# A change to a kernel

A Trainium2 kernel in Tile. Each change is traced through the code before it is run; then its result is given, and at the end why.

## The inputs

From the reference program:

~~~python
D_MODEL = 1024
BATCH = 1
SEQ = 128
DEPTH = 2
DEC_BATCH = 1
DEC_SEQ = 512
PAST_LEN = 128
GRID_W = 64
ROPE_BASE = 10000.0
EPS = 1e-6
Q_BLOCK = 128
H_A = 4
DK_A = 64
DV_A = 128
GATE_RANK = 16
GATE_TAU = 16.0
CHUNK = 64
W_A = H_A * DV_A
H_B = 8
Q_RANK = 384
KV_RANK = 256
NOPE_B = 64
ROPE_B = 32
V_B = 64
QK_B = NOPE_B + ROPE_B
W_B = H_B * V_B
H_C = 4
D_C = 64
W_C = H_C * 2 * D_C
D_FF = 4 * D_MODEL
N_BRANCH = 3
IN_WIDTHS = (H_A * DK_A, H_A * DK_A, W_A, W_A, 2 * GATE_RANK, Q_RANK, KV_RANK, ROPE_B, H_C * 2 * D_C, H_C * 2 * D_C, W_C, N_BRANCH * D_MODEL)
IN_COLS = sum(IN_WIDTHS)
kernel_name = 'hybrid_gla_mla_diff_prefix_dit_step'
~~~

The reference program's inputs, by name, type and shape:

~~~text
x_prompt: float32 [1, 128, 1024]
x_sample: float32 [1, 512, 1024]
state_gla: float32 [1, 2, 2, 4, 64, 128]
cache_mla_ckv: float32 [1, 2, 128, 256]
cache_mla_krope: float32 [1, 2, 128, 32]
cache_diff_k: float32 [1, 2, 128, 4, 2, 64]
cache_diff_v: float32 [1, 2, 128, 4, 128]
c: float32 [1, 1024]
c_ctx: float32 [1024]
w_mod: float32 [2, 1024, 6144]
b_mod: float32 [2, 6144]
g_norm1: float32 [2, 1024]
g_norm2: float32 [2, 1024]
w_in: float32 [2, 1024, 6848]
w_gla_a2: float32 [2, 2, 16, 256]
b_gla_a: float32 [2, 2, 256]
g_gla_out: float32 [2, 128]
g_mla_qa: float32 [2, 384]
g_mla_kva: float32 [2, 256]
w_mla_uq: float32 [2, 384, 768]
w_mla_uk: float32 [2, 256, 512]
w_mla_uv: float32 [2, 256, 512]
g_mla_q: float32 [2, 96]
g_mla_k: float32 [2, 96]
g_diff_q: float32 [2, 64]
g_diff_k: float32 [2, 64]
lam_qk: float32 [2, 4, 64]
g_diff_sub: float32 [2, 128]
w_o_gla: float32 [2, 512, 1024]
w_o_mla: float32 [2, 512, 1024]
w_o_diff: float32 [2, 512, 1024]
w_out: float32 [2, 1024, 1024]
w_mlp1: float32 [2, 1024, 4096]
w_mlp2: float32 [2, 4096, 1024]
~~~

## The kernel

This version passes the check below. Parts that the changes do not touch are left out, as marked.

~~~python
import math
from contextlib import ExitStack, contextmanager
import numpy as np
import concourse.bacc as bacc
import concourse.bass as bass
import concourse.tile as tile
from concourse import mybir
from concourse.bass_utils import run_bass_kernel_spmd
F32 = mybir.dt.float32
F32R = mybir.dt.float32r
I32 = mybir.dt.int32
U8 = mybir.dt.uint8
# ... lines 13 to 15 left out
PSUM = bass.MemoryType.PSUM
DRAM = bass.MemoryType.DRAM
D = 1024
DEPTH = 2
# ... lines 20 to 28 left out
TAGS = {
    "wraw": ("w", 2), "whi": ("w", 3), "wlo": ("w", 3), "xraw": ("w2", 1), "xhi": ("w2", 3), "xlo": ("w2", 3), "hh": ("h", 8), "hl": ("h", 8),
    "sm_m": ("small", 4), "sm_b": ("small", 4), "sm_s0": ("small", 4), "sm_s1": ("small", 4), "sm_r": ("small", 4),
    "rowb": ("tab", 1), "tabmq": ("tab", 1), "tabmk": ("tab", 1), "lampr": ("tab", 1),
    "krn": ("tab", 1), "aan": ("tab", 1), "krg": ("tab", 1), "krc": ("tab", 1), "sskr": ("tab", 1),
    "nlam": ("tab", 1), "ghalf": ("tab", 1), "gsub": ("tab", 1), "gqk": ("tab", 1),
    "x": ("x", 8), "sqacc": ("nrm", 1), "sqt": ("nrm", 2), "nt": ("nrm", 3),
    "ya": ("gla", 2), "yb": ("yb", 2), "yc": ("dif", 4), "pd0": ("dif", 4), "pd1": ("dif", 2), "gth": ("gth", 3),
    "qdn": ("lat", 5), "kvn": ("lat", 5), "junk": ("lat", 1), "ckvc": ("lat", 1), "latp": ("lat", 2),
    "latq": ("latT", 6), "latk": ("latT", 4),
    "gla_q": ("gla", 1), "gla_k": ("gla", 1), "gla_es": ("gla", 1), "gla_p": ("gla", 10), "gla_v": ("gla", 5),
    "wa2": ("gla", 1), "aT": ("gla", 2), "gla_t0": ("gla", 2), "gla_t1": ("gla", 2),
    "gla_t2": ("gla", 2), "gla_A": ("gla", 2), "gla_o": ("gla", 2),
    **{f"gla_z{h}": ("gla", 1) for h in LEVELS},
    "mla_sq": ("mla", 1), "mla_v": ("mla", 6), "mla_kn": ("mla", 6), "mla_qn": ("mla", 5),
    "mla_pp": ("mla", 2), "mla_qh": ("mla", 2), "mla_ql": ("mla", 2), "mla_kh": ("mla", 2), "mla_kl": ("mla", 2),
    "pt": ("att", 4), "mla_th": ("mla", 2), "mla_tl": ("mla", 2), "mla_tmp": ("mla", 1), "mla_tmp2": ("mla", 1),
    "rt1_32": ("tab", 1), "rt2_32": ("tab", 1), "rt1_64": ("dif", 1), "rt2_64": ("dif", 1),
    "tabdq": ("dif", 1), "tabdk": ("dif", 1), "df_q": ("dif", 5), "df_k": ("dfr", 5), "df_v": ("dif", 10),
    "df_sq": ("dif", 1), "df_qh": ("dif", 2), "df_ql": ("dif", 2), "df_kh": ("dif", 2), "df_kl": ("dif", 2),
    "df_kc": ("dif", 2), "df_vc": ("dif", 2), "df_at": ("dif", 3), "df_pp0": ("dif", 1), "df_pp1": ("dif", 1),
    "df_atp": ("dif", 2), "df_ysq": ("dif", 1), "df_yn": ("dif", 2),
# ... lines 51 to 57 stand in the diff
        self.nc, self.tc, self.a = nc, tc, a
    def S(self, shape, dt, name):
# ... lines 60 to 68 stand in the diff
        self.turn += 1
        raw = self.S(shape, F32, c + "raw")
        nc.sync.dma_start(raw, src)
        hi = self.S(shape, F32R, c + "hi")
        lo = self.S(shape, F32R, c + "lo")
        nc.scalar.copy(hi, raw)
        eng = nc.gpsimd if WP[self.phase][self.turn % 2] else nc.vector
        eng.tensor_tensor(lo, raw, hi.bitcast(F32), op=ALU.subtract)
        return hi, lo
    def mm3(self, out, wh, wl, xh, xl, first, last):
        mm = self.nc.tensor.matmul
        mm(out, wh, xh, start=first, stop=False)
        mm(out, wh, xl, start=False, stop=False)
        mm(out, wl, xh, start=False, stop=last)
    def gemm(self, out, ws, hs, c0, c1):
        n = len(hs)
        for k in range(n):
            (wh, wl), (xh, xl) = ws[k], hs[k]
            self.mm3(out, wh, wl, xh[:, c0:c1], xl[:, c0:c1], k == 0, k == n - 1)
    def gemm_nat(self, out, ws, hs, t0):
        n = len(hs)
# ... lines 90 to 92 left out
    def rsqrt(self, out, ss, inv_n, n):
        nc = self.nc
        v = self.S([128, n], F32, f"rq_v{n}")
        nc.vector.tensor_scalar(v, ss, inv_n, EPS, op0=ALU.mult, op1=ALU.add)
        t = self.S([128, n], F32, f"rq_t{n}")
        nc.vector.tensor_scalar(t.bitcast(I32), v.bitcast(I32), 1, None, op0=ALU.logical_shift_right)
        nc.vector.tensor_scalar(out.bitcast(I32), t.bitcast(I32), -1.0, float(0x5F3759DF), op0=ALU.mult, op1=ALU.add)
        for _ in range(3):
            nc.vector.tensor_tensor(t, out, out, op=ALU.mult)
            nc.vector.scalar_tensor_tensor(t, t, -0.5, v, op0=ALU.mult, op1=ALU.mult)
            nc.vector.scalar_tensor_tensor(out, t, 1.5, out, op0=ALU.add, op1=ALU.mult)
# ... lines 104 to 107 left out
    def fill(self, n):
        while n > 0 and self.fillq:
            if next(self.fillq[0], self) is self:
# ... lines 111 to 117 left out
    def consts(self):
        nc, a = self.nc, self.a
        C = lambda shape, name, dt=F32: self.cst.tile(list(shape), dt, name=name)
        self.ident = C([128, 128], "ident")
        nc.sync.dma_start(self.ident, a["ident"])
# ... lines 123 to 128 left out
        self.modv = [C([128, 48, 2], f"modv{l}") for l in range(DEPTH)]
        self.moda = [C([128, 48, 2], f"moda{l}") for l in range(DEPTH)]
    def consts2(self):
        nc, a = self.nc, self.a
        C = lambda shape, name, dt=F32: self.cst.tile(list(shape), dt, name=name)
        self.tri = C([128, 128], "tri")
        nc.sync.dma_start(self.tri, a["tri"])
        self.mask = C([128, len(LEVELS), 128], "mask", U8)
        for i in range(len(LEVELS)):
            m = self.S([128, 128], F32, "maskf")
            nc.sync.dma_start(m, a["mask"][:, i])
            nc.vector.tensor_copy(self.mask[:, i], m)
        self.rope = C([128, 4, 192], "rope")
        nc.sync.dma_start(self.rope, a["rope"])
    def cond(self):
        nc = self.nc
        self.csil = self.cst.tile([128, 16], F32, name="csil")
        nc.sync.dma_start(self.csil, self.a["cond"])
        th = self.S([128, 16], F32, "cth")
        nc.scalar.activation(th, self.csil, AF.Tanh, scale=0.5)
# ... lines 149 to 158 stand in the diff
        nc.sync.dma_start(w, self.a["wmod"][l, i])
# ... lines 160 to 166 stand in the diff
    def mod_first(self):
        nc = self.nc
        for b, i0 in enumerate((8, 0, 12, 4)):
            p = self.P([128, 512], "g")
            for j in range(2):
                w = self.S([128, 4, 512], F32, "mraw")
                nc.sync.dma_start(w, self.a["wmods"][b, j])
                for k in range(4):
                    nc.tensor.matmul(p[0:2], self.csil[:, j * 4 + k::8], w[:, k],
                                     start=(j + k == 0), stop=(j + k == 4))
            row = self.S([2, 512], F32, "mrow")
            nc.scalar.copy(row, p[0:2])
            p = self.P([128, 4, 2], "g")
            for i in range(4):
                nc.tensor.transpose(p[:, i], row[:, i * 128:i * 128 + 128], self.ident[0:2, 0:2])
            nc.vector.tensor_copy(self.modv[0][:, i0:i0 + 4], p)
            self.mod_fin(0, i0, 4)
    def mod_fin(self, l, i0, n):
        nc = self.nc
        kind = i0 // 8
        sl = slice(i0, i0 + n)
        nc.vector.tensor_tensor(
            self.moda[l][:, sl], self.modv[l][:, sl],
            self.bmod[:, l, sl].unsqueeze(2).to_broadcast([128, n, 2]), op=ALU.add)
        if kind in (1, 4):
            g0 = (0 if kind == 1 else 8) + i0 % 8
            nc.vector.scalar_tensor_tensor(
                self.moda[l][:, sl], self.moda[l][:, sl], 1.0,
                self.vec[:, l, g0:g0 + n].unsqueeze(2).to_broadcast([128, n, 2]), op0=ALU.add, op1=ALU.mult)
# ... lines 196 to 204 left out
    def stat_add(self, x, half):
# ... lines 206 to 213 left out
        nc.vector.tensor_tensor(self.sq[:, c0:c1], self.sq[:, c0:c1], t[:, :c1 - c0], op=ALU.add)
# ... lines 215 to 220 left out
    def norm_scale(self, half):
# ... lines 222 to 225 left out
        st = bc[:, 384:384 + nt]
        for i in range(nt):
            nc.tensor.matmul(st[:, i:i + 1], self.sq[:, c0 + i * 128:c0 + i * 128 + 128], self.one)
        r = self.S([128, nt], F32, f"nr{nt}")
        self.rsqrt(r, st, 1.0 / D, nt)
        for i in range(nt):
            nc.tensor.matmul(bc[:, i * 128:i * 128 + 128], r[:, i:i + 1].to_broadcast([128, 128]), self.ident)
    def norm_apply(self, l, which, xs, half, ks):
# ... lines 234 to 237 left out
        for k in ks:
            t = self.S([128, 384], F32, "nt")
            for p0, p1, s in PARTS[half]:
# ... lines 241 to 245 left out
                nc.vector.scalar_tensor_tensor(
                    self.h[k][1][:, p0:p1], tp, sh, self.h[k][0][:, p0:p1].bitcast(F32), op0=ALU.add, op1=ALU.subtract)
    def tables(self, l):
        nc = self.nc
        row = self.S([128, ROW], F32, "rowb")
        nc.sync.dma_start(row, self.a["row"][l:l + 1].to_broadcast([128, ROW]))
        self.row = row
        self.tab = {}
# ... lines 254 to 258 left out
        nc.vector.tensor_reduce(out=ls, in_=pr, axis=AX.X, op=ALU.add)
# ... lines 260 to 262 left out
        nc.vector.scalar_tensor_tensor(
            self.nlam, ls[:, 1:2], -lam_init, ls[:, 0:1], op0=ALU.add, op1=ALU.subtract)
        self.lam_init = lam_init
    def rope_tables(self, which):
        nc = self.nc
        for nm, g0, n, o in which:
            cs = self.S([128, 4, 2, n], F32, f"tab{nm}")
            g = self.row[:, g0:g0 + n]
            nc.gpsimd.tensor_tensor(
                cs[:, :, 0], self.rope[:, :, o:o + n], g.unsqueeze(1).to_broadcast([128, 4, n]), op=ALU.mult)
            q = n // 4
            gs = g.rearrange("p (a b c) -> p a b c", a=2, b=2)
            for tt in range(4):
                sv = self.rope[:, tt, o + n:o + 2 * n].rearrange("p (a b c) -> p a b c", a=2, b=2)
                dv = cs[:, tt, 1].rearrange("p (a b c) -> p a b c", a=2, b=2)
                for b in range(2):
                    nc.gpsimd.tensor_tensor(dv[:, :, b], sv[:, :, b], gs[:, :, 1 - b], op=ALU.mult)
            self.tab[nm] = cs
    def rotate(self, out, x, tab, tt, grp, n, eng):
        cs = self.tab[tab]
        q = n // 4
        t1 = self.S([128, grp, n], F32, f"rt1_{n}")
        t2 = self.S([128, grp, n], F32, f"rt2_{n}")
        eng.tensor_tensor(t1, x, cs[:, tt, 0].unsqueeze(1).to_broadcast([128, grp, n]), op=ALU.mult)
        for b in range(2):
            for hf in range(2):
                i0 = hf * 2 * q + (1 - b) * q
                o0 = hf * 2 * q + b * q
                eng.tensor_tensor(
                    t2[:, :, o0:o0 + q], x[:, :, i0:i0 + q],
                    cs[:, tt, 1, o0:o0 + q].unsqueeze(1).to_broadcast([128, grp, q]), op=ALU.mult)
        eng.tensor_tensor(out, t1, t2, op=ALU.add)
    def proj_tail(self, l, h):
        nc = self.nc
        w = [self.load_w(self.a["wn2"][l, j], [128, 4, 192]) for j in range(2)]
        ws = [(w[k // 4][0][:, k % 4], w[k // 4][1][:, k % 4]) for k in range(8)]
        self.krn = self.S([128, 5, 32], F32, "krn")
# ... lines 300 to 318 stand in the diff
    def gla_gates(self, l):
        nc = self.nc
        wa = self.S([33, 512], F32, "wa2")
        nc.sync.dma_start(wa, self.a["wa2"][l])
        e = self.S([128, 5, 512], F32, "gla_es")
        m = [self.S([128, 512], F32, "gla_p") for t in range(5)]
        for tt in range(5):
            pt = self.P([128, 512], "gt")
            nc.tensor.transpose(pt[0:33, 0:128], self.aan[:, tt], self.ident)
            at = self.S([33, 128], F32, "aT")
            nc.vector.tensor_copy(at, pt[0:33, 0:128])
            z = self.P([128, 512], "gt")
            nc.tensor.matmul(z, at, wa)
            nc.vector.tensor_scalar(m[tt], z, 0.0, None, op0=ALU.min)
            nc.vector.scalar_tensor_tensor(e[:, tt], m[tt], 2.0, z, op0=ALU.mult, op1=ALU.subtract)
            nc.scalar.activation(e[:, tt], e[:, tt], AF.Exp)
        nc.scalar.activation(e, e, AF.Ln, bias=1.0)
        for tt in range(5):
            nc.vector.tensor_tensor(m[tt], m[tt], e[:, tt], op=ALU.subtract)
        self.g = m
# ... lines 339 to 342 left out
        for hd in range(4):
# ... lines 344 to 352 left out
    def gla_r(self, l, h, js):
        nc = self.nc
        for j in js:
            w = self.load_w(self.a["wfm"][l, 4 + j], [128, 8, 128])
            ws = [(w[0][:, k], w[1][:, k]) for k in range(8)]
            for c0, c1 in HALVES:
# ... lines 359 to 362 left out
                nc.scalar.activation(t[:, :n], p[:, :n], AF.Tanh, scale=0.5)
                nc.vector.scalar_tensor_tensor(t[:, :n], t[:, :n], 1.0, p[:, :n], op0=ALU.add, op1=ALU.mult)
                nc.sync.dma_start(self.yr[:, j, c0:c1], t[:, :n])
                yield
    def gla_prefix(self, l):
        nc = self.nc
        self.PI, self.PF = [], []
        for c in range(5):
            p = self.P([128, 4, 128], "gt")
            for hd in range(4):
                nc.tensor.matmul(p[:, hd], self.g[c][:, hd * 128:hd * 128 + 128], self.tri)
            pi = self.S([128, 4, 128], F32, "gla_p")
            pf = self.S([128, 4, 128], F32, "gla_p")
            nc.scalar.copy(pi, p)
            nc.gpsimd.memset(pf[64:128, :, 0:1], 0.0)
            nc.vector.tensor_copy(pf[0:64], p[0:64])
            nc.scalar.copy(pf[64:128, :, 1:128], p[64:128, :, 0:127])
            self.PI.append(pi)
            self.PF.append(pf)
    def gla_state(self, l):
        nc = self.nc
        st = self.S([128, 4, 4, 128], F32, "gla_es")
# ... lines 385 to 392 stand in the diff
            ek = self.S([128, 4, 128], F32, "gla_t0")
            nc.gpsimd.tensor_tensor(ek[0:64], tot[0:64].to_broadcast([64, 4, 128]), pf[0:64], op=ALU.subtract)
            nc.scalar.activation(ek[0:64], ek[0:64], AF.Exp)
            nc.scalar.activation(ek[64:128], pf[64:128], AF.Exp)
            nc.vector.tensor_tensor(ek, ek, self.kd[:, :, c * 128:c * 128 + 128], op=ALU.mult)
            p = self.P([128, 4, 128], "gt")
            for hd in range(4):
                nc.tensor.transpose(p[:, hd], ek[:, hd], self.ident)
            kn = self.S([128, 4, 128], F32, "gla_t1")
            nc.scalar.copy(kn, p)
            p = self.P([128, 4, 128], "go")
            for hd in range(4):
                nc.tensor.matmul(p[:, hd], kn[:, hd], self.v[c][:, hd * 128:hd * 128 + 128])
            ds[c] = p
            if c == 4:
# ... lines 408 to 420 stand in the diff
        pi, pf = self.PI[c], self.PF[c]
        q, k = self.qd[:, :, cs], self.kd[:, :, cs]
        A = self.S([128, 4, 128], F32, "gla_A")
        def lv(ap, h):
            return ap.rearrange("p a (n u h) -> p a n u h", u=2, h=h)
        for li, h in enumerate(LEVELS + (1,)):
            n = 64 // h
            dt = self.S([128, 4, 128], F32, "gla_t0")
            mid = lv(pi, h)[:, :, :, 0, h - 1:h].to_broadcast([128, 4, n, h])
            d5, f5 = lv(dt, h), lv(pf, h)
            for hd in range(1):
                nc.gpsimd.tensor_tensor(d5[:, :, :, 1], f5[:, :, :, 1], mid, op=ALU.subtract)
                nc.gpsimd.tensor_tensor(d5[:, :, :, 0], mid, f5[:, :, :, 0], op=ALU.subtract)
            nc.scalar.activation(dt, dt, AF.Exp)
            kt = self.S([128, 4, 128], F32, "gla_t1")
            qt = self.qz[h] if h > 1 else self.S([128, 4, 128], F32, "gla_t2")
            k5, q5 = lv(kt, h), lv(qt, h)
            ki, qi = lv(k, h), lv(q, h)
            for r, u in ((0, 1), (64, 0)):
                rs = slice(r, r + 64)
# ... lines 441 to 447 left out
            p = self.P([128, 4, 128], "go")
# ... lines 449 to 452 left out
            else:
                nc.vector.copy_predicated(A, self.mask[:, li - 1].unsqueeze(1).to_broadcast([128, 4, 128]), p)
        if c < 4:
            ei = self.S([128, 4, 128], F32, "gla_t0")
            nc.gpsimd.tensor_tensor(
                ei[64:128], pi[64:128, :, 127:128].to_broadcast([64, 4, 128]), pf[64:128], op=ALU.subtract)
# ... lines 459 to 461 left out
        o = self.P([128, 4, 128], "go")
        for hd in range(4):
            nc.tensor.matmul(o[:, hd], A[:, hd], self.v[c][:, hd * 128:hd * 128 + 128], start=True, stop=(c == 4))
            if c < 4:
                nc.tensor.matmul(o[:, hd], ei[:, hd], self.st[c][:, hd], start=False, stop=True)
# ... lines 467 to 469 left out
        nc.vector.tensor_reduce(out=ss, in_=sq, axis=AX.X, op=ALU.add)
# ... lines 471 to 473 left out
        nc.vector.tensor_tensor(on, o, r.unsqueeze(2).to_broadcast([128, 4, 128]), op=ALU.mult)
        p = self.P([128, 4, 128], "gt")
        for hd in range(4):
            nc.tensor.transpose(p[:, hd], on[:, hd], self.ident)
        y = self.S([128, 4, 128], F32, "ya")
        nc.sync.dma_start(y, self.yr[:, :, cs])
        nc.vector.scalar_tensor_tensor(y, p, self.ghalf, y, op0=ALU.mult, op1=ALU.mult)
# ... lines 481 to 493 left out
    def mla_down(self, l, h):
        self.qdn = [self.S([128, 384], F32, "qdn") for t in range(5)]
        self.kvn = [self.S([128, 256], F32, "kvn") for t in range(5)]
        gens = [self.proj_tail(l, h), self.proj_nat(l, 2, h, self.kvn),
                self.proj_nat(l, 3, h, [q[:, 0:256] for q in self.qdn])]
# ... lines 499 to 503 left out
    def mla_latent(self, l):
        nc = self.nc
        ss = self.S([128, 3, 5], F32, "mla_ss")
        for tt in range(5):
            for i, (src, n) in enumerate(((self.qdn[tt], 384), (self.kvn[tt], 256), (self.krn[:, tt], 32))):
                j = self.S([128, 384], F32, "junk")
# ... lines 510 to 516 left out
        for tt in range(5):
# ... lines 518 to 522 left out
        for i in range(5):
# ... lines 524 to 530 left out
            for tt in range(4):
                nc.tensor.transpose(p[:, tt], src[tt][:, f * 128:f * 128 + 128], self.ident)
# ... lines 533 to 537 left out
            nc.tensor.transpose(p[:, 0], src[4][:, f * 128:f * 128 + 128], self.ident)
# ... lines 539 to 545 left out
            if isq:
                self.qdT.append((hi, lo))
            else:
                self.ckvT.append((hi, lo))
                nc.sync.dma_start(self.a["o_ckv"][l, :, f], f32)
        self.krg = self.S([128, 6, 32], F32, "krg")
        krc = self.S([128, 32], F32, "krc")
        nc.sync.dma_start(krc, self.a["krc"][l])
        j = self.S([128, 384], F32, "junk")
        nc.scalar.activation(j[:, :32], krc, AF.Square, accum_out=self.sskr[:, 4:5])
        gk = self.row[:, 160:192]
        for tt in range(4):
# ... lines 558 to 560 left out
    def mla_keys(self, l, grp):
# ... lines 562 to 572 left out
        for kt in range(6):
# ... lines 574 to 579 left out
            nc.vector.tensor_reduce(out=ssk[:, kt], in_=sq[:, :, 0:64], axis=AX.X, op=ALU.add)
            nc.vector.tensor_scalar(ssk[:, kt], ssk[:, kt], self.sskr[:, kt:kt + 1], None, op0=ALU.add)
            kn.append(k)
            yield
        self.rsqrt(rk.rearrange("p a b -> p (a b)"), ssk.rearrange("p a b -> p (a b)"), 1.0 / 96, 24)
        for kt in range(6):
            k = kn[kt]
            nc.vector.tensor_tensor(
                k[:, :, 0:64], k[:, :, 0:64],
                rk[:, kt].unsqueeze(2).to_broadcast([128, 4, 64]), op=ALU.mult)
            nc.gpsimd.tensor_tensor(
                k[:, :, 64:96], self.krg[:, kt:kt + 1].to_broadcast([128, 4, 32]),
                rk[:, kt].unsqueeze(2).to_broadcast([128, 4, 32]), op=ALU.mult)
        for tt in range(5):
# ... lines 594 to 599 left out
            nc.vector.tensor_reduce(out=ssq[:, tt], in_=sq, axis=AX.X, op=ALU.add)
            if tt < 4:
                self.rotate(q[:, :, 64:96], q[:, :, 64:96], "mq", tt, 4, 32, nc.vector)
            else:
                nc.vector.tensor_tensor(
                    q[:, :, 64:96], q[:, :, 64:96],
                    self.row[:, 128:160].unsqueeze(1).to_broadcast([128, 4, 32]), op=ALU.mult)
            qn.append(q)
# ... lines 608 to 610 left out
    def mla_values(self, l, grp):
# ... lines 612 to 615 left out
        for kt in range(6):
# ... lines 617 to 623 left out
            self.vv.append(v)
    def softmax(self, sc, rq, out, tag):
        nc = self.nc
        nm = self.S([128, 1], F32, f"sm_m")
        ax = AX.XY if len(sc.shape) == 3 else AX.X
        nc.vector.tensor_reduce(out=nm, in_=sc, axis=ax, op=ALU.max, negate=True)
# ... lines 630 to 632 left out
        nc.scalar.activation(out, sc, AF.Exp, bias=b, scale=rq, accum_out=s)
        return s
    def mla_stack(self, grp, hd):
        nc, gqk = self.nc, self.gqk
        qn, kn, rq = self.up[grp]
        p = self.P([128, 512], "t")
        for tt in range(4):
            nc.tensor.transpose(p[0:96, tt * 128:tt * 128 + 128], qn[tt][:, hd], self.ident)
# ... lines 641 to 646 left out
        for tt in range(4):
            nc.tensor.transpose(p[0:96, tt * 128:tt * 128 + 128], kn[tt][:, hd], self.ident)
# ... lines 649 to 653 left out
        for i, src in enumerate((kn[4], kn[5], qn[4])):
            nc.tensor.transpose(p[0:96, i * 128:i * 128 + 128], src[:, hd], self.ident)
# ... lines 656 to 661 left out
    def mla_scores(self, grp, hd, qp, stk):
# ... lines 663 to 666 left out
        for qt in (2 * qp, 2 * qp + 1):
            cs = slice(qt * 128, qt * 128 + 128)
            sc = self.P([128, 2, 512], "sc")
            for j in range(2):
                ks = slice(j * 320, j * 320 + 320)
                self.mm3(sc[:, j, 0:320], qh[:, cs], ql[:, cs], kh[:, ks], kl[:, ks], True, True)
            pt = self.S([128, T], F32, "pt")
            s = self.softmax(sc[:, :, 0:320], rq[:, qt, hd:hd + 1], pt.rearrange("p (a b) -> p a b", a=2), 0)
# ... lines 675 to 677 left out
            pts.append(pt)
        return pts
    def mla_values_dot(self, hd, qp, pts, pv):
# ... lines 681 to 683 left out
        for k0 in (0, 2, 4):
            nk = min(2, 5 - k0)
            p = self.P([128, 512], "t")
            for i in range(nk):
                for j in range(2):
                    nc.tensor.transpose(
                        p[:, i * 256 + j * 128:i * 256 + j * 128 + 128],
                        pts[j][:, (k0 + i) * 128:(k0 + i) * 128 + 128], self.ident)
# ... lines 692 to 701 left out
    def mla_prompt(self, grp, hd, stk, pp):
        nc = self.nc
        qh, ql, kh, kl = stk
        sc = self.P([128, 512], "t")
        self.mm3(sc[:, 0:128], qh[:, 512:640], ql[:, 512:640], kh[:, 640:768], kl[:, 640:768], True, True)
        s = self.softmax(sc[:, 0:128], self.up[grp][2][:, 4, hd:hd + 1], pp, 0)
# ... lines 708 to 710 left out
    def mla_prompt_dot(self, pr, pp, yb, o):
        nc = self.nc
        p = self.P([128, 512], "t")
        for e in range(2):
            nc.tensor.transpose(p[:, e * 128:e * 128 + 128], pp[:, e], self.ident)
# ... lines 716 to 725 left out
        for e in range(2):
# ... lines 727 to 730 left out
            nc.vector.tensor_tensor(
                yb[main:main + 64, 512:640], pv[main:main + 64, cs], tmp[main:main + 64], op=ALU.add)
        nc.sync.dma_start(self.yd[1][:, o], yb)
    def mla_attend(self, l):
# ... lines 735 to 739 left out
        for i, (g, hd, qp) in enumerate(steps):
# ... lines 741 to 756 left out
                self.mla_prompt_dot(*later)
                later = None
            if g == 0 and hd >= 2:
                for _ in range(4):
                    next(ups, None)
            else:
                self.fill(FM)
            if qp == 1:
                main, oth = (0, 64) if hd % 2 == 0 else (64, 0)
                tmp = self.S([128, 512], F32, "mla_tmp")
                nc.scalar.copy(tmp[main:main + 64], pv[oth:oth + 64])
                nc.vector.tensor_tensor(
                    yb[main:main + 64, 0:512], pv[main:main + 64], tmp[main:main + 64], op=ALU.add)
                if hd % 2:
                    later = (hd // 2, pp, yb, g * 2 + hd // 2)
                if hd % 2 and ((g, hd) == (0, 3) or i + 1 == len(steps)):
                    self.mla_prompt_dot(*later)
                    later = None
                if (g, hd) == (0, 3):
                    self.mla_values(l, 1)
# ... lines 777 to 783 stand in the diff
        tab, g0 = (("dq", 0), ("dk", 64))[i]
        ss = self.S([128, 5, 4], F32, "df_ss")
        for tt in range(5):
            sq = self.S([128, 4, 64], F32, "df_sq")
            x4 = x[tt].rearrange("p (a b) -> p a b", a=4)
            nc.gpsimd.tensor_tensor(sq, x4, x4, op=ALU.mult)
            nc.vector.tensor_reduce(out=ss[:, tt], in_=sq, axis=AX.X, op=ALU.add)
        r = self.S([128, 5, 4], F32, "df_r")
        self.rsqrt(r.rearrange("p b c -> p (b c)"), ss.rearrange("p b c -> p (b c)"), 1.0 / 64, 20)
        for tt in range(5):
            x4 = x[tt].rearrange("p (a b) -> p a b", a=4)
            if tt < 4:
                self.rotate(x4, x4, tab, tt, 4, 64, nc.vector if i == 0 else nc.gpsimd)
            else:
                nc.vector.tensor_tensor(
                    x4, x4, self.row[:, g0:g0 + 64].unsqueeze(1).to_broadcast([128, 4, 64]), op=ALU.mult)
            if i == 1:
                nc.vector.tensor_tensor(
                    x4, x4, r[:, tt].unsqueeze(2).to_broadcast([128, 4, 64]), op=ALU.mult)
        if i == 1:
            nc.sync.dma_start(self.a["o_dk"][l, :, ch * 256:ch * 256 + 256], x[4])
# ... lines 805 to 807 left out
        self.rqd[ch] = rq
    def diff_heads(self, q, k, hd, kc):
# ... lines 810 to 815 left out
        for x, hi, lo in ((q, qh, ql), (k, kh, kl)):
            p = self.P([128, 512], "t")
            for tt in range(4):
                nc.tensor.transpose(p[:, tt * 128:tt * 128 + 128], x[tt][:, cs], self.ident)
            self.split(p, 512, hi[:, 0:512], lo[:, 0:512])
        p = self.P([128, 512], "t")
        nc.tensor.transpose(p[:, 0:128], q[4][:, cs], self.ident)
        nc.tensor.transpose(p[:, 128:256], k[4][:, cs], self.ident)
# ... lines 824 to 827 left out
    def diff_scores(self, hd, qp, stk, rq, s0):
        qh, ql, kh, kl = stk
        As = []
        for qt in (2 * qp, 2 * qp + 1):
            cs = slice(qt * 128, qt * 128 + 128)
            ps_, ss_ = [], []
            for c in range(2):
                rs = slice(c * 64, c * 64 + 64)
                sc = self.P([128, 2, 512], "sc")
                for j in range(2):
                    kk = slice(j * 320, j * 320 + 320)
                    self.mm3(sc[:, j, 0:320], qh[rs, cs], ql[rs, cs], kh[rs, kk], kl[rs, kk], True, True)
                pt = self.S([128, T], F32, f"pd{c}")
                ss_.append(self.softmax(sc[:, :, 0:320], rq[:, qt, hd * 2 + c:hd * 2 + c + 1],
                                        pt.rearrange("p (a b) -> p a b", a=2), c))
                ps_.append(pt)
            self.diff_mix(ps_[0], ps_[1], ss_, s0[:, qt:qt + 1])
            As.append(ps_[0])
        return As
    def diff_dot(self, hd, qp, As, vs, py):
# ... lines 848 to 850 left out
        for k0 in (0, 2, 4):
            nk = min(2, 5 - k0)
            p = self.P([128, 512], "t")
            for i in range(nk):
                for j in range(2):
                    nc.tensor.transpose(
                        p[:, i * 256 + j * 128:i * 256 + j * 128 + 128],
                        As[j][:, (k0 + i) * 128:(k0 + i) * 128 + 128], self.ident)
# ... lines 859 to 865 left out
    def diff_prompt(self, hd, stk, rq, s0):
# ... lines 867 to 869 left out
        for c in range(2):
            rs = slice(c * 64, c * 64 + 64)
            cs = slice(c * 256, c * 256 + 128)
            sc = self.P([128, 512], "t")
            self.mm3(sc[:, 0:128], qh[rs, 512:640], ql[rs, 512:640], kh[rs, 640:768], kl[rs, 640:768], True, True)
            pt = self.S([128, 128], F32, f"df_pp{c}")
            ss_.append(self.softmax(sc[:, 0:128], rq[:, 4, hd * 2 + c:hd * 2 + c + 1], pt, c))
            pps.append(pt)
        self.diff_mix(pps[0], pps[1], ss_, s0)
        p = self.P([128, 512], "t")
        nc.tensor.transpose(p[:, 0:128], pps[0], self.ident)
# ... lines 881 to 889 left out
    def diff_attend(self, l, h):
        nc = self.nc
        steps = [(ch, hd, qp) for ch in range(2) for hd in range(2) for qp in range(2)]
        kcs, vcs, stk, s0, pts = {}, {}, {}, {}, {}
        def load(ch):
            kcs[ch] = self.S([128, 2, 128], F32, "df_kc")
            nc.sync.dma_start(kcs[ch], self.a["kdc"][l, :, ch * 2:ch * 2 + 2])
            vcs[ch] = self.S([128, 256], F32, "df_vc")
            nc.sync.dma_start(vcs[ch], self.a["vdc"][l, :, ch * 256:ch * 256 + 256])
        def head(ch, hd):
            stk[ch, hd] = self.diff_heads(self.raw[ch, 0], self.raw[ch, 1], hd, kcs[ch])
            s0[ch, hd] = self.S([128, 4], F32, "df_s0")
        def scores(ch, hd, qp):
            return self.diff_scores(hd, qp, stk[ch, hd], self.rqd[ch], s0[ch, hd])
# ... lines 904 to 908 left out
        def store(ch, yc):
            for e in range(2):
                nc.sync.dma_start(self.yd[2][:, ch * 2 + e], yc[e])
        for i, (ch, hd, qp) in enumerate(steps):
# ... lines 913 to 920 left out
            v = self.raw[ch, 2]
# ... lines 922 to 925 left out
            if qp == 0:
                py = self.P([128, 4, 128], "y")
                ats.append(self.diff_prompt(hd, stk[ch, hd], self.rqd[ch], s_p[:, hd:hd + 1]))
            self.diff_dot(hd, qp, pts.pop(i), v[0:4] + [vcs[ch]], py)
            if ch == 0:
                for _ in range(5):
                    next(nxt, None)
            self.fill(FD[ch])
# ... lines 934 to 936 left out
            if qp == 1:
                later.append(self.diff_out(l, py, s0[ch, hd], 4, [yc[hd]]))
            if hd == 1 and qp == 1:
# ... lines 940 to 942 left out
                later.append(self.diff_out(l, yp, s_p, 2, yc))
                later.append(lambda ch=ch, yc=yc: store(ch, yc))
# ... lines 945 to 947 left out
    def diff_mix(self, p0, p1, ss_, s0):
# ... lines 949 to 953 left out
        nc.vector.scalar_tensor_tensor(p0, p1, rt, p0, op0=ALU.mult, op1=ALU.add)
    def diff_out(self, l, py, s0, n, out):
# ... lines 956 to 963 left out
        nc.vector.tensor_reduce(out=ss, in_=sq[:, :n], axis=AX.X, op=ALU.add)
# ... lines 965 to 969 left out
        nc.vector.tensor_tensor(yn[:, :n], yn[:, :n], r.unsqueeze(2).to_broadcast([128, n, 128]), op=ALU.mult)
        def tail():
            p = self.P([128, 512], "t")
            for i in range(n):
                nc.tensor.transpose(p[:, i * 128:i * 128 + 128], yn[:, i], self.ident)
# ... lines 975 to 980 left out
    def gates(self, l, b, m, h):
# ... lines 982 to 984 left out
        for c0, c1 in HALVES:
            p = self.P([128, 512], "g")
            self.gemm(p[:, :c1 - c0], ws, h, c0, c1)
            res.append(p)
        return res
    def gates_early(self, l, b, h, ms):
        nc = self.nc
        for m in ms:
            self.early.add((b, m))
            w = self.load_w(self.a["wfm"][l, 8 + b * 8 + m], [128, 8, 128])
            ws = [(w[0][:, k], w[1][:, k]) for k in range(8)]
            for c0, c1 in HALVES:
# ... lines 997 to 1000 left out
                nc.scalar.activation(t[:, :n], p[:, :n], AF.Tanh, scale=0.5)
# ... lines 1002 to 1004 left out
    def merge(self, l, b, h):
        nc = self.nc
        ys = []
        for j in range(4):
# ... lines 1009 to 1013 left out
            ys.append((yh, yl))
        outs = []
# ... lines 1016 to 1018 left out
        for m in range(8):
# ... lines 1020 to 1025 left out
            else:
                for p, (c0, c1) in zip(self.gates(l, b, m, h), HALVES):
                    nc.scalar.activation(t[:, c0:c1], p[:, :c1 - c0], AF.Tanh, scale=0.5)
            if b == 2:
                mh = self.S([128, T], F32R, "mh")
                ml = self.S([128, T], F32R, "ml")
                outs.append((mh, ml))
            for i, (c0, c1) in enumerate(HALVES):
# ... lines 1034 to 1036 left out
                nc.vector.scalar_tensor_tensor(t[:, c0:c1], t[:, c0:c1], 1.0, p[:, :n], op0=ALU.add, op1=ALU.mult)
                if b:
                    nc.gpsimd.tensor_tensor(mg[m][:, c0:c1], mg[m][:, c0:c1], t[:, c0:c1], op=ALU.add)
# ... lines 1040 to 1042 left out
        return outs
    def add_res(self, l, kind, m, half, p, src, dst, o=0):
        c0 = HALVES[half][0]
        for p0, p1, s in PARTS[half]:
            self.nc.vector.scalar_tensor_tensor(
                dst[:, p0:p1], p[:, p0 - c0:p1 - c0], self.moda[l][:, kind * 8 + m, s:s + 1], src[:, p0 - o:p1 - o],
                op0=ALU.mult, op1=ALU.add)
# ... lines 1050 to 1075 left out
    def mlp(self, l, xs, h, last):
        nc = self.nc
        for j in range(4):
# ... lines 1079 to 1100 left out
            for m, i in self.order(0, SK[2] if j == 3 and not last else 0):
                if j == 3 and not last and (m, i) == (8 - SK[2], 1):
                    self.norm(l + 1, 0, xs, 0)
                if m not in wts:
                    w = self.load_w(self.a["w2"][l, j, m], [128, 8, 128])
                    wts[m] = [(w[0][:, k], w[1][:, k]) for k in range(8)]
                c0, c1 = HALVES[i]
                p = self.P([128, 512], "g")
                self.gemm(p[:, :c1 - c0], wts[m], hid, c0, c1)
                self.add_res(l, 5, m, i, p, xs[m], xs[m])
                if i and j < 3:
                    self.mod_some(1)
                if j == 3 and not last:
                    self.stat_add(xs[m], i)
                if j == 3:
                    dst = self.a["o_x"][:, m] if last else self.xs_dram[:, m]
                    nc.sync.dma_start(dst[:, c0:c1], xs[m][:, c0:c1])
        if not last:
            self.norm(l + 1, 0, xs, 1)
    @contextmanager
    def pool(self, *names, side=None, space=None):
        with ExitStack() as st:
            kw = {} if space is None else {"space": space}
            for n in names:
                p = st.enter_context(self.tc.tile_pool(name=n, bufs=1, side=side, reuse_waits="tile", **kw))
                self.pools[n] = p
# ... lines 1127 to 1137 stand in the diff
        with ExitStack() as top:
            op = top.enter_context
            self.cst = op(tc.tile_pool(name="cst", bufs=1))
            dr = op(tc.tile_pool(name="dr", bufs=1, space=DRAM))
            op(self.pool("small", "tab", "w", "h"))
            self.xs_dram = dr.tile([128, 8, T], F32, name="xs_dram")
            self.gd = [dr.tile([128, 8, T], F32, name=f"gd{b}") for b in range(3)]
            self.yr = dr.tile([128, 4, T], F32, name="yr")
            self.yd = [dr.tile([128, 4, T], F32, name=f"yd{b}") for b in range(3)]
            self.consts()
            self.cond()
            w2, xp, nx = ExitStack(), ExitStack(), ExitStack()
# ... lines 1150 to 1156 stand in the diff
                nc.sync.dma_start(xs[k], a["x"][:, k])
                for i in range(2):
                    self.stat_add(xs[k], i)
            self.mod_first()
            self.norm_begin()
            for half in range(2):
                self.norm_scale(half)
            for k in (0, 4):
                for half in range(2):
                    self.norm_apply(0, 0, xs, half, range(k, k + 4))
            self.consts2()
# ... lines 1168 to 1177 stand in the diff
        nc.vector.tensor_scalar(self.ghalf, self.vec[:, l, 16:17], 0.5, None, op0=ALU.mult)
        self.gsub = self.S([128, 1], F32, "gsub")
        nc.vector.tensor_scalar(self.gsub, self.vec[:, l, 24:25], 1.0 - self.lam_init, None, op0=ALU.mult)
        self.gqk = self.S([96, 1], F32, "gqk")
        nc.vector.tensor_tensor(self.gqk, self.vec[0:96, l, 22:23], self.vec[0:96, l, 23:24], op=ALU.mult)
        self.mid, self.fillq, self.early, self.up, self.raw, self.rqd = False, [], set(), {}, {}, {}
        fl, lat, latT, mla = ExitStack(), ExitStack(), ExitStack(), ExitStack()
        fl.enter_context(self.pool("gth"))
        latT.enter_context(self.pool("latT"))
        lat.enter_context(self.pool("lat"))
        self.fillq.append(self.gla_r(l, h, range(4)))
        self.fillq.append(self.gates_early(l, 0, h, range(8)))
# ... lines 1190 to 1195 stand in the diff
        self.mla_latent(l)
        lat.close()
        w2.close()
        mla.enter_context(self.pool("yb", "att", "mla"))
        self.fill(1)
        self.drain(self.mla_keys(l, 0))
# ... lines 1202 to 1217 stand in the diff
        for i in range(2):
            self.drain(self.proj_nat(l, i, h, [v[:, i * 256:i * 256 + 256] for v in self.v]))
        self.gla_prefix(l)
        self.gla_state(l)
# ... lines 1222 to 1232 stand in the diff
        self.diff_prep(l, 0, 0)
        self.drain(self.diff_proj(l, 0, 2, h))
        nc.sync.dma_start(self.a["o_dv"][l, :, 0:256], self.raw[0, 2][4])
        self.fill(2)
        self.diff_attend(l, h)
        while self.mid:
# ... lines 1239 to 1248 stand in the diff
        self.pending = [(l, i) for i in range(16, 48)] if l == 0 else []
        if l + 1 < DEPTH:
            self.pending += [(l + 1, i) for i in range(48)]
        if self.pending:
            w2.enter_context(self.pool("mj", side="right"))
        xp.enter_context(self.pool("x"))
        mo.enter_context(self.pool("mo"))
        mrg.enter_context(self.pool("mrg"))
        if self.pending:
            self.cond_rows()
        self.merge(l, 0, h)
        self.merge(l, 1, h)
        ms = self.merge(l, 2, h)
        mrg.close()
        self.phase = 5
        w2.enter_context(self.pool("w2", side="right"))
        nrm.enter_context(self.pool("nrm"))
        xin.enter_context(self.pool("xin"))
        xs = self.out_proj(l, ms, (lambda m: a["x"][:, m]) if l == 0 else (lambda m: self.xs_dram[:, m]))
        xin.close()
        for st in (nrm, mo):
            st.close()
        nx = ExitStack()
        nx.enter_context(self.pool("nrm"))
# ... lines 1273 to 1279 stand in the diff
    def tab(dim):
        nf = dim // 4
        inv = (np.float32(10000.0) ** (-np.arange(nf, dtype=np.float32) / np.float32(nf))).astype(np.float32)
        c, s = [], []
        for pos in (row, col):
            ang = (pos[:, None] * inv[None, :]).astype(np.float32)
            co, si = np.cos(ang).astype(np.float32), np.sin(ang).astype(np.float32)
            c += [co, co]
            s += [-si, si]
        return np.concatenate(c, 1), np.concatenate(s, 1)
    cd, sd = tab(64)
    cm, sm = tab(32)
    full = np.concatenate([cd, sd, cm, sm], 1)
    return np.ascontiguousarray(full.reshape(4, 128, 192).transpose(1, 0, 2))
def _level_masks():
    s, t = np.arange(128)[:, None], np.arange(128)[None, :]
    out = []
    for h in LEVELS[1:] + (1,):
        same = (s // (2 * h)) == (t // (2 * h))
        out.append(same if h == 1 else same & ((s // h) != (t // h)))
    return np.ascontiguousarray(np.stack(out, 1).astype(np.float32))
def _ktile(w, n):
    *b, k, m = w.shape
    return np.moveaxis(w.reshape(*b, k // 128, 128, m), -3, -2)
def _cols(w, n):
    *b, k, m = w.shape
# ... lines 1306 to 1308 left out
def _layout(i):
# ... lines 1310 to 1324 left out
    ch = [w[:, :, 512:768], w[:, :, 768:1024], w[:, :, 1952:2208], w[:, :, 1568:1824]]
    for c in range(2):
        for o in (2240, 2752, 3264):
            ch.append(w[:, :, o + c * 256:o + c * 256 + 256])
    ch = np.stack(ch, 1)
    d["wn"] = np.ascontiguousarray(ch.reshape(DEPTH, 10, 2, 4, 128, 256).transpose(0, 1, 2, 4, 3, 5))
# ... lines 1331 to 1348 left out
    w2 = g["w_mlp2"].reshape(DEPTH, 4, 1024, D)
    d["w2"] = _cols(w2, 128)
# ... lines 1351 to 1364 left out
    st = g["state_gla"][0]
    d["state"] = np.ascontiguousarray(st.transpose(0, 1, 3, 2, 4).reshape(DEPTH, 128, 4, 128))
# ... lines 1367 to 1371 left out
    d["ident"] = np.eye(128, dtype=f)
# ... lines 1373 to 1387 left out
def _unlayout(r):
    x = r["o_x"].transpose(1, 0, 2).reshape(D, T).T
    st = r["o_st"].reshape(DEPTH, 2, 64, 4, 128).transpose(0, 1, 3, 2, 4)[None]
    ckv = r["o_ckv"].transpose(0, 3, 2, 1).reshape(1, DEPTH, 128, 256)
    return (
        np.ascontiguousarray(x[NL:])[None], np.ascontiguousarray(x[:NL])[None], np.ascontiguousarray(st),
        np.ascontiguousarray(ckv), r["o_kr"][None], r["o_dk"].reshape(1, DEPTH, 128, 4, 2, 64),
        r["o_dv"].reshape(1, DEPTH, 128, 4, 128))
def kernel(**inputs):
# ... lines 1397 to 1399 left out
    for k, v in d.items():
        a[k] = nc.dram_tensor(k, v.shape, mybir.dt.from_np(v.dtype), kind="ExternalInput").ap()
# ... lines 1402 to 1407 left out
~~~

## The check

Each version is built for the chip and then run in the instruction-level simulator with its race detector on. The run must end, and the outputs must be finite and agree with the reference within bounds. A version can fail by a data race, a semaphore race, a deadlock, NaN or inf, wrong values, a read of memory that it has not written, or a refusal by the build. The simulator fills memory that was never written with NaN and refuses most reads of bytes that still belong to an earlier tile. Tile gives a tile its slot at its first write; tiles of one tag take their slots in the order in which the code first writes them, while other ready work may be reordered; a deadlock over slots is found when the kernel is built.

## Change 1, to the kernel above

~~~diff
--- before.py
+++ after.py
@@ -51,7 +51,12 @@
     "yin": ("mrg", 2), "yh": ("mrg", 4), "yl": ("mrg", 4), "th": ("mrg", 2), "mh": ("mo", 8), "ml": ("mo", 8),
     "xin": ("xin", 4), "mjunk": ("mj", 1), "mraw": ("st", 6), "mrow": ("st", 2), "uh": ("mlp", 8), "ul": ("mlp", 8), "relu": ("mlp", 3),
 }
-PSB = {"pm": {"condb": 1, "g": 3, "n": 1}, "pn": {"g": 6, "n": 2}, "pq": {"g": 8}, "pgla": {"g": 2, "go": 4, "gt": 2}, "patt": {"g": 2, "f": 1, "sc": 2, "y": 1}}
+BANKS = {
+    "dense": {"g": "ggf", "n": "y"},
+    "start": {"g": "gsfs", "t": "gsfs", "f": "gsfs", "n": "y"},
+    "att": {"t": "g"},
+    "gla": {"gt": "g", "go": "s", "g": "fy", "f": "fy"},
+}
 ROW = 448
 class Net:
     def __init__(self, nc, tc, a):
@@ -60,9 +65,21 @@
         pool, bufs = TAGS[name] if name in TAGS else ("small", 2)
         return self.pools[pool].tile(list(shape), dt, name=name, tag=name, bufs=bufs)
     def P(self, shape, name):
-        if name not in PSB[self.psn]:
-            name = "g"
-        return self.ps.tile(list(shape), F32, name=name, tag=name, bufs=PSB[self.psn][name])
+        seq = BANKS[self.stage].get(name, name)
+        self.turns[name] = self.turns.get(name, -1) + 1
+        tag = seq if name == "sc" else seq[self.turns[name] % len(seq)]
+        if tag != "s":
+            return self.ps.tile(list(shape), F32, name=tag, tag=tag, bufs={"sc": 2, "g": 2}.get(tag, 1))
+        if self.spare is None:
+            t = self.ps.tile([128, 2, 512], F32, name="sc", tag="sc", bufs=2)
+            self.spare, t = t[:, 1], t[:, 0]
+        else:
+            t, self.spare = self.spare, None
+        if len(shape) == 3:
+            t = t[:, 0:shape[1] * shape[2]].rearrange("p (a b) -> p a b", a=shape[1])
+        return t
+    def banks(self, stage):
+        self.stage, self.turns, self.spare = stage, {}, None
     def load_w(self, src, shape):
         nc = self.nc
         c = "wx"[self.turn % 2] if "w2" in self.open else "w"
@@ -149,10 +166,13 @@
         nc.vector.scalar_tensor_tensor(self.csil, th, 1.0, self.csil, op0=ALU.add, op1=ALU.mult)
         nc.vector.tensor_scalar(self.csil, self.csil, 0.5, None, op0=ALU.mult)
     def cond_rows(self):
-        cb = self.P([128, 16, 128], "condb")
-        for j in range(16):
-            self.nc.tensor.matmul(cb[:, j], self.csil[:, j:j + 1].to_broadcast([128, 128]), self.ident)
-        self.condb = cb.rearrange("p (s j) n -> p s (j n)", s=2)
+        self.condb = []
+        for s in range(2):
+            cb = self.P([128, 8, 128], "sc")
+            for j in range(8):
+                c = self.csil[:, s * 8 + j:s * 8 + j + 1]
+                self.nc.tensor.matmul(cb[:, j], c.to_broadcast([128, 128]), self.ident)
+            self.condb.append(cb.rearrange("p j n -> p (j n)"))
     def mod_tile(self, l, i):
         nc = self.nc
         w = self.S([128, 1024], F32, "wraw")
@@ -160,7 +180,7 @@
         for s in range(2):
             junk = self.S([128, 1024], F32, "mjunk")
             nc.vector.tensor_tensor_reduce(
-                out=junk, in0=w, in1=self.condb[:, s], scale=1.0, scalar=0.0,
+                out=junk, in0=w, in1=self.condb[s], scale=1.0, scalar=0.0,
                 op0=ALU.mult, op1=ALU.add, accum_out=self.modv[l][:, i, s:s + 1])
         if i % 8 == 7:
             self.mod_fin(l, i - 7, 8)
@@ -300,19 +320,19 @@
         self.aan = self.S([128, 5, 33], F32, "aan")
         nc.vector.memset(self.aan[:, :, 32:33], 1.0)
         for tt in range(5):
-            p = self.P([128, 512], "gf"[tt % 2])
+            p = self.P([128, 512], "g")
             self.gemm_nat(p[:, :192], ws, h, tt * 128)
             nc.scalar.copy(self.qdn[tt][:, 256:384], p[:, 0:128])
             nc.vector.tensor_copy(self.krn[:, tt], p[:, 128:160])
             nc.vector.tensor_copy(self.aan[:, tt, 0:32], p[:, 160:192])
             yield
         nc.sync.dma_start(self.a["o_kr"][l], self.krn[:, 4])
-    def proj_nat(self, l, idx, h, outs, tag="gf"):
+    def proj_nat(self, l, idx, h, outs, tag="g"):
         nc = self.nc
         w = [self.load_w(self.a["wn"][l, idx, j], [128, 4, 256]) for j in range(2)]
         ws = [(w[k // 4][0][:, k % 4], w[k // 4][1][:, k % 4]) for k in range(8)]
         for tt in range(5):
-            p = self.P([128, 512], tag[tt % len(tag)])
+            p = self.P([128, 512], tag)
             self.gemm_nat(p[:, :256], ws, h, tt * 128)
             nc.scalar.copy(outs[tt], p[:, :256])
             yield
@@ -385,8 +405,11 @@
         st = [st[:, c] for c in range(4)]
         nc.sync.dma_start(st[0][0:64], self.a["state"][l, 0:64])
         nc.sync.dma_start(st[3][64:128], self.a["state"][l, 64:128])
-        ds, et = {}, self.S([128, 5, 4], F32, "gla_et")
-        for c in (4, 0, 3, 1, 2):
+        ds, et, self.carried = {}, self.S([128, 5, 4], F32, "gla_et"), 0
+        for c in (4, 0, 3, 1, None, 2, None, None):
+            if c is None:
+                self.gla_carry(st, ds, et)
+                continue
             pi, pf = self.PI[c], self.PF[c]
             tot = pi[:, :, 127:128]
             nc.scalar.activation(et[:, c], tot.rearrange("p a b -> p (a b)"), AF.Exp)
@@ -408,13 +431,15 @@
                 d = self.S([128, 4, 128], F32, "gla_t2")
                 nc.scalar.copy(d, p)
                 nc.sync.dma_start(self.a["o_st"][l], d)
-        for i in range(3):
-            for r, c, n in ((0, i, i + 1), (64, 3 - i, 2 - i)):
-                for hd in range(4):
-                    nc.vector.scalar_tensor_tensor(
-                        st[n][r:r + 64, hd], st[c][r:r + 64, hd], et[r:r + 64, c, hd:hd + 1],
-                        ds[c][r:r + 64, hd], op0=ALU.mult, op1=ALU.add)
         self.st = st
+    def gla_carry(self, st, ds, et):
+        i = self.carried
+        self.carried += 1
+        for r, c, n in ((0, i, i + 1), (64, 3 - i, 2 - i)):
+            for hd in range(4):
+                self.nc.vector.scalar_tensor_tensor(
+                    st[n][r:r + 64, hd], st[c][r:r + 64, hd], et[r:r + 64, c, hd:hd + 1],
+                    ds[c][r:r + 64, hd], op0=ALU.mult, op1=ALU.add)
     def gla_chunk(self, l, c):
         nc = self.nc
         cs = slice(c * 128, c * 128 + 128)
@@ -777,7 +802,7 @@
     def diff_proj(self, l, ch, i, h):
         r = [self.S([128, 256], F32, f"df_{'qkv'[i]}") for t in range(5)]
         self.raw[ch, i] = r
-        return self.proj_nat(l, 4 + ch * 3 + i, h, r, "f" if ch else "gf")
+        return self.proj_nat(l, 4 + ch * 3 + i, h, r, "f")
     def diff_prep(self, l, ch, i):
         nc = self.nc
         x = self.raw[ch, i]
@@ -1127,11 +1152,6 @@
                 self.open.add(n)
                 st.callback(self.open.discard, n)
             yield p
-    def psum(self, name):
-        st = ExitStack()
-        self.ps = st.enter_context(self.pool(name, space=PSUM))
-        self.psn = name
-        return st
     def run(self):
         nc, tc, a = self.nc, self.tc, self.a
         self.pools, self.open, self.turn, self.phase = {}, set(), 0, 0
@@ -1150,7 +1170,8 @@
             w2.enter_context(self.pool("w2", side="right"))
             xp.enter_context(self.pool("x"))
             nx.enter_context(self.pool("nrm", "st"))
-            pm = self.psum("pn")
+            self.ps = op(self.pool("ps", space=PSUM))
+            self.banks("start")
             xs = [self.S([128, T], F32, "x") for k in range(8)]
             self.stat_begin()
             for k in range(8):
@@ -1168,10 +1189,10 @@
             for l in range(DEPTH):
                 for st in (nx, xp):
                     st.close()
-                xp, nx, pm, w2 = self.layer(l, self.h, w2, pm)
-            for st in (nx, xp, pm, w2):
+                xp, nx, w2 = self.layer(l, self.h, w2)
+            for st in (nx, xp, w2):
                 st.close()
-    def layer(self, l, h, w2, ps):
+    def layer(self, l, h, w2):
         nc, tc, a = self.nc, self.tc, self.a
         self.tables(l)
         self.ghalf = self.S([128, 1], F32, "ghalf")
@@ -1190,6 +1211,7 @@
         self.fillq.append(self.gates_early(l, 1, h, range(8)))
         self.fillq.append(self.gates_early(l, 2, h, range(8)))
         self.phase = 0
+        self.banks("start")
         self.mla_down(l, h)
         self.phase = 1
         self.fill(4)
@@ -1202,16 +1224,15 @@
         self.fill(1)
         self.mla_values(l, 0)
         self.fill(2)
-        ps.close()
-        ps = self.psum("patt")
+        self.banks("att")
         self.mla_attend(l)
-        for st in (mla, latT, ps):
+        for st in (mla, latT):
             st.close()
         self.phase = 2
         dfr, gla, dif = ExitStack(), ExitStack(), ExitStack()
         dfr.enter_context(self.pool("dfr", side="right"))
         gla.enter_context(self.pool("gla"))
-        ps = self.psum("pgla")
+        self.banks("gla")
         self.gla_gates(l)
         self.gla_qk(l, h)
         self.v = [self.S([128, 512], F32, "gla_v") for t in range(5)]
@@ -1222,11 +1243,11 @@
         self.fill(2)
         self.gla_chunks(l)
         self.drain(self.diff_proj(l, 0, 1, h))
-        for st in (gla, ps):
+        for st in (gla,):
             st.close()
         self.phase = 3
         dif.enter_context(self.pool("dif"))
-        ps = self.psum("patt")
+        self.banks("att")
         self.rope_tables((("dq", 0, 64, 0), ("dk", 64, 64, 0)))
         self.drain(self.diff_proj(l, 0, 0, h))
         self.diff_prep(l, 0, 1)
@@ -1239,10 +1260,10 @@
             self.fill(1)
         for g in self.fillq:
             g.close()
-        for st in (dif, ps, dfr):
+        for st in (dif, dfr):
             st.close()
         fl.close()
-        pm = self.psum("pm" if l == 0 else "pn")
+        self.banks("dense")
         self.phase = 4
         w2 = ExitStack()
         xp, mo, nrm, xin, mrg = (ExitStack() for _ in range(5))
@@ -1273,7 +1294,7 @@
         self.phase = 6
         with self.pool("mlp"):
             self.mlp(l, xs, self.h, l + 1 == DEPTH)
-        return xp, nx, pm, w2
+        return xp, nx, w2
 def _rope_tables():
     t = np.arange(NL)
     row, col = (t // GRID_W).astype(np.float32), (t % GRID_W).astype(np.float32)
~~~

### Trace

1. Hunks in order.
   - `PSB` becomes `BANKS`: a name maps to a sequence of tags per stage.
   - `P` rotates over that sequence; `s` hands out halves of a two-bank `sc` tile. `banks` resets the rotation and the spare half.
   - `cond_rows`: one four-bank `condb` tile becomes two `sc` tiles of shape [128, 8, 128]. `mod_tile` indexes a list.
   - `proj_tail` and `proj_nat` ask for `g` instead of alternating `g`/`f`. `diff_proj` always asks for `f`.
   - `gla_state` interleaves the carries with the chunks; `gla_carry` is new.
   - `psum` is removed. One pool `ps` lives for the whole run, and stage changes replace pool closes.

2. Bank total. Tags reached from the printed names are `g` (2 tiles, 1 bank each), `f` (1), `y` (1) and `sc` (2 tiles, 2 banks each). That is 2 + 1 + 1 + 4 = 8 banks, and PSUM has 8 banks of 2 KiB per partition, as the Trainium skill's PSUM page states. A name missing from a stage's map would take its own first letter as tag. No printed request does that with a letter outside this set. The sum fits exactly.

3. Halves of `sc`. `t[:, 0]` and `t[:, 1]` are [128, 512] each, so 2048 bytes and one bank each. For [128, 4, 128], `t[:, 0:512].rearrange(...)` gives the same shape as before; for [128, 4, 2] it takes 8 columns. A matmul with `start=True` clears bits only in its own bank, so two open halves do not clear each other. This is legal.

4. `cond_rows`. [128, 8, 128] fp32 is 4096 bytes, two banks. Each matmul writes 128 columns inside one bank. `in1=self.condb[s]` is [128, 1024], the shape that `self.condb[:, s]` had, and it is the only PSUM input of that instruction. Both `sc` slots stay held while `mod_tile` runs. The dense map sends `g` to `g`,`g`,`f` and `n` to `y`, so no mapped name there needs `sc`.

5. `gla_state` and two `sc` slots. Does any `ds` need a third tile too early? From a fresh pair, c=4 takes A0, c=0 A1, c=3 B0, c=1 B1. Then carry 0 reads `ds[0]` and `ds[3]`. c=2 takes a new tile C0 and needs A back. A's readers are the copies of c=4 and carry 0's read of `ds[0]`, all issued earlier. Carry 1 reads `ds[1]` and `ds[2]`; carry 2 reads `ds[2]` and `ds[1]`. Neither touches A. With odd parity, c=4 sits alone with an older half, and c=1 needs only that tile back. `et[:, 0]` and `et[:, 3]` are written before carry 0, and `et[:, 1]` and `et[:, 2]` before carries 1 and 2. The recurrence is unchanged, so this reordering holds.

6. Norm banks. Before the change the first stage used `"pn": {"g": 6, "n": 2}`. Now `"start"` has `"n": "y"`, and `bufs={"sc": 2, "g": 2}.get(tag, 1)` gives `y` one slot. Is more than one `n` tile live at once? `norm_scale` writes `bc[:, i * 128:i * 128 + 128]` from column 0 and its sums at `bc[:, 384:384 + nt]`. The line that obtains `bc` is left out. The old sizes pin it down: `pm` had condb 4 banks, g 3, n 1, so an `n` tile is one bank. Both halves write column 0 upward and the sums at 384, so the two halves cannot share one bank while both are live.

7. The caller in `run`:
   `for half in range(2): self.norm_scale(half)`
   `for k in (0, 4): for half in range(2): self.norm_apply(0, 0, xs, half, range(k, k + 4))`
   Both scales are issued before any apply. Half 0's factors are read for k = 0..3, then half 1's for k = 0..3, then half 0's for k = 4..7, then half 1's for k = 4..7. Half 0's tile is therefore live from its `norm_scale` to the third apply, and half 1's tile from its own scale to the fourth. Two slots served this; one slot is left.

8. Can reordering rescue it? Half 1's first write to `bc` needs the `y` slot, so it waits for half 0's release, which depends on all of half 0's readers, including k = 4..7. Half 0's first apply (k = 0..3) can run early, as it does not need half 1. Its third apply must write `nt` tiles (tag `nt`, 3 slots). Tiles of one tag are first written in code order, so the `nt` tiles of half 1, k = 0..3 come first. The chain of the second apply needs half 1's `bc` to finish. Even if an `nt` tile's first write did not read `bc`, only three slots exist for four tiles and none would be released. The cycle is: bc(1) waits for the release of bc(0), that for half 0's k = 4..7, that for the `nt` slots or turn of half 1's k = 0..3, and that for bc(1).

9. Does the later use share this? In `mlp`, `self.norm(l + 1, 0, xs, 0)` is issued well before `self.norm(l + 1, 0, xs, 1)`. Layer 0 ran there with `n: 1`, which fits one half finishing before the next begins. So one slot suffices in the dense stage and not at the start.

10. Other places, briefly. `y` in `att` is a single slot as in the old `patt`. `f` and `g` there keep 1 and 2 slots, and `sc` keeps 2. In the stage `gla`, `g` and `f` rotate over `f` and `y` with one slot each, and the printed users drain each tile at once. The removed pool closes carried waits between stages. Slot release by tag replaces them, and Tile adds those waits.

11. Forecast: the first fault met is the slot cycle at the start, in the norm before layer 0. It does not depend on timing, and the build's slot allocation should find it as a deadlock. What remains uncertain is the hidden line that names the bank for `bc`; the shapes and the old counts point to `n`.

Verdict before the run: it deadlocks (chance of passing: 9 in 100).

### Result

The version deadlocked.

~~~text
DeadlockException: Deadlock detected!
Tile aan_15484 (needed by I-15485, InstMemset from kernel.py::321) is waiting for a slot of tag 'aan' (without tag= or offset=, a tile's tag is its name) of pool 'tab' (bufs=1); all of that tag's slots are held by aan_501.
Tile ghalf_15446 (needed by I-15447, InstTensorScalarPtr from kernel.py::1199) is waiting for a slot of tag 'ghalf' (without tag= or offset=, a tile's tag is its name) of pool 'tab' (bufs=1); all of that tag's slots are held by ghalf_463.
Tile gsub_15448 (needed by I-15449, InstTensorScalarPtr from kernel.py::1201) is waiting for a slot of tag 'gsub' (without tag= or offset=, a tile's tag is its name) of pool 'tab' (bufs=1); all of that tag's slots are held by gsub_465.
Tile gqk_15450 (needed by I-15451, InstTensorTensor from kernel.py::1203) is waiting for a slot of tag 'gqk' (without tag= or offset=, a tile's tag is its name) of pool 'tab' (bufs=1); all of that tag's slots are held by gqk_467.
Tile y_298 (needed by I-299, InstMatmult from kernel.py::248) is waiting for a slot of tag 'y' (without tag= or offset=, a tile's tag is its name) of pool 'ps' (bufs=1); all of that tag's slots are held by y_278.
Tile rowb_15417 (needed by I-15418, InstDMACopy from kernel.py::271) is waiting for a slot of tag 'rowb' (without tag= or offset=, a tile's tag is its name) of pool 'tab' (bufs=1); all of that tag's slots are held by rowb_434.
Tile krc_16189 (needed by I-16190, InstDMACopy from kernel.py::578) is waiting for a slot of tag 'krc' (without tag= or offset=, a tile's tag is its name) of pool 'tab' (bufs=1); all of that tag's slots are held by krc_1206.
Tile wraw_1290 (needed by I-1291, InstDMACopy from kernel.py::88) is waiting for a slot of tag 'wraw' (without tag= or offset=, a tile's tag is its name) of pool 'w' (bufs=2); all of that tag's slots are held by wraw_1255, wraw_925.
[cut]
~~~

## Trying a fix

Steps 7 and 8 found it: y_298, awaited by I-299 from kernel.py::248, is the second half's `n` tile, and y_278 the first half's, holding tag 'y' of pool 'ps' (bufs=1). The start stage must supply two banks; tag `f` is idle there. The message is cut.

~~~diff
--- before.py
+++ after.py
@@ -54,5 +54,5 @@
 BANKS = {
     "dense": {"g": "ggf", "n": "y"},
-    "start": {"g": "gsfs", "t": "gsfs", "f": "gsfs", "n": "y"},
+    "start": {"g": "gsfs", "t": "gsfs", "f": "gsfs", "n": "yf"},
     "att": {"t": "g"},
     "gla": {"gt": "g", "go": "s", "g": "fy", "f": "fy"},
~~~

The two halves alternate between `y` and `f`, so neither waits for the other. The `f` tile of `mod_first` is copied out earlier, and the next `f` request comes after the last apply, which closes the cycle. The total stays at eight banks. The risk is a second cycle hidden by the first: a left-out user of `go` halves, or norms of layer 1's dense stage, which had two `n` slots and now have one. Chance of passing: 77 in 100.

The patched version passed the check.

The pass confirms the cure: the halves' norm tiles hold `y` and `f`, and the one `n` slot of `dense` sufficed. The patched version was not run on a chip. "tag `f` is idle there" is false of the whole stage: `"g": "gsfs"` reaches `f` in `mod_first`, and is done with it before the norm. "which closes the cycle" is worded the wrong way round: the second bank breaks the cycle. The change is kept; the next `f` request now waits for the second half's release. No printed place needs the same mend.

## Why change 1 failed

The rule comes from the code and Tile's slot order: two tiles of one tag that are live together need two slots when the first one's last readers stand behind work that needs the second. Before the change `"pn": {"g": 6, "n": 2}` gave the norm's two halves a slot each. That the cycle closes through the turn of the `nt` tiles, which are first written in code order, is likely, since it rests partly on left-out lines.

On a chip. The build stops while the instructions are being ordered, so no program exists and nothing reaches a chip.

The trace in hindsight. Steps 6 to 8 decided it. Step 2 is false in "would take its own first letter as tag": `seq[self.turns[name] % len(seq)]` walks through all the letters of an unmapped name, so only a one-letter name, or `sc`, which is kept whole, stays on its own tag. The 8-bank sum, 2 + 1 + 1 + 4, stands. Step 6 rested on the left-out line that obtains `bc`; the waiting `y` tile settles that it maps to `y`. Step 8's `nt` link rested partly on left-out lines of `norm_apply`, and the message as printed does not show it. Step 9 rested on the unprinted `norm`; the patched version passed with `"n": "y"` left in `dense`, which bears it out.

To carry over. When pools of PSUM tiles are merged into shared tags, count for each stage how many tiles that fall on one tag, of whatever name, are live together, from first write to last read in issue order, and compare that with the slots of the tag. Where there are more tiles than slots, it is a deadlock if the last readers of the tiles that hold the slots stand behind work that needs the waiting tile.
